# A change to a kernel

A Trainium2 kernel in Tile. Each change is traced through the code before it is run; then its result is given, and at the end why.

## The inputs

From the reference program:

~~~python
D_MODEL = 2048
BATCH = 1
SEQ = 256
DEPTH = 1
N_FOX_HEADS = 8
FOX_HEAD_DIM = D_MODEL // 16
FOX_WIDTH = N_FOX_HEADS * FOX_HEAD_DIM
N_MLSTM_HEADS = 4
MLSTM_V_DIM = D_MODEL // 8
MLSTM_QK_DIM = MLSTM_V_DIM // 2
MLSTM_WIDTH = N_MLSTM_HEADS * MLSTM_V_DIM
MLSTM_QK_WIDTH = N_MLSTM_HEADS * MLSTM_QK_DIM
MIX_WIDTH = FOX_WIDTH + MLSTM_WIDTH
CONV_WIDTH = 4
D_FF = ((8 * D_MODEL // 3 + 255) // 256) * 256
Q_BLOCK = 128
MLSTM_CHUNK = 64
N_ADA = 9
ALPHA = (2 * DEPTH) ** 0.25
BETA = (8 * DEPTH) ** -0.25
LN_EPS = 1e-5
COL_FOX_Q = 0
COL_FOX_K = COL_FOX_Q + FOX_WIDTH
COL_FOX_V = COL_FOX_K + FOX_WIDTH
COL_FOX_F = COL_FOX_V + FOX_WIDTH
COL_MLSTM_Q = COL_FOX_F + N_FOX_HEADS
COL_MLSTM_K = COL_MLSTM_Q + MLSTM_QK_WIDTH
COL_MLSTM_V = COL_MLSTM_K + MLSTM_QK_WIDTH
COL_MLSTM_I = COL_MLSTM_V + MLSTM_WIDTH
COL_MLSTM_F = COL_MLSTM_I + N_MLSTM_HEADS
COL_MLSTM_O = COL_MLSTM_F + N_MLSTM_HEADS
IN_WIDTH = COL_MLSTM_O + MLSTM_WIDTH
_drawn_inputs = setup_inputs
def setup_inputs(seed: int = 0) -> dict:
    key = jax.random.key(seed)
    ks = jax.random.split(key, 24)
    f32 = jnp.float32
    def nrm(k, shape, s):
        return jax.random.normal(k, shape, f32) * s
    D = D_MODEL
    return {
        'x': nrm(ks[0], (BATCH, SEQ, D), 1.0),
        'c': nrm(ks[1], (BATCH, D), 1.0),
        'w_ada': nrm(ks[2], (DEPTH, D, N_ADA * D), 0.1 * D ** -0.5),
        'b_ada': nrm(ks[3], (DEPTH, N_ADA * D), 0.01),
        'ffn1_w_in': nrm(ks[4], (DEPTH, D, 2 * D_FF), D ** -0.5),
        'ffn1_w_out': nrm(ks[5], (DEPTH, D_FF, D), BETA * D_FF ** -0.5),
        'ln1_g': 1.0 + nrm(ks[6], (DEPTH, D), 0.05),
        'ln1_b': nrm(ks[7], (DEPTH, D), 0.02),
        'w_in': nrm(ks[8], (DEPTH, D, IN_WIDTH), D ** -0.5),
        'fox_f_bias': jnp.linspace(1.0, 6.0, N_FOX_HEADS, dtype=f32)[None, :] + nrm(ks[9], (DEPTH, N_FOX_HEADS), 0.1),
        'mlstm_conv_w': nrm(ks[10], (DEPTH, CONV_WIDTH, 2 * MLSTM_QK_WIDTH), CONV_WIDTH ** -0.5),
        'mlstm_conv_b': nrm(ks[11], (DEPTH, 2 * MLSTM_QK_WIDTH), 0.02),
        'mlstm_i_bias': nrm(ks[12], (DEPTH, N_MLSTM_HEADS), 0.1),
        'mlstm_f_bias': jnp.linspace(3.0, 6.0, N_MLSTM_HEADS, dtype=f32)[None, :] + nrm(ks[13], (DEPTH, N_MLSTM_HEADS), 0.1),
        'mlstm_norm_g': 1.0 + nrm(ks[14], (DEPTH, MLSTM_WIDTH), 0.05),
        'w_out': nrm(ks[15], (DEPTH, MIX_WIDTH, D), BETA * MIX_WIDTH ** -0.5),
        'ln2_g': 1.0 + nrm(ks[16], (DEPTH, D), 0.05),
        'ln2_b': nrm(ks[17], (DEPTH, D), 0.02),
        'ffn2_w_in': nrm(ks[18], (DEPTH, D, 2 * D_FF), D ** -0.5),
        'ffn2_w_out': nrm(ks[19], (DEPTH, D_FF, D), BETA * D_FF ** -0.5),
        'ln3_g': 1.0 + nrm(ks[20], (DEPTH, D), 0.05),
        'ln3_b': nrm(ks[21], (DEPTH, D), 0.02),
    }
def setup_inputs(seed=0):
    import zlib
    import numpy as np
    out = dict(_drawn_inputs(seed))
    spreads = {}
    factors = {'b_ada': 5.098,
     'mlstm_conv_b': 7.331,
     'mlstm_i_bias': 200.0,
     'mlstm_norm_g': 6.076,
     'ln2_b': 2.802,
     'ln3_b': 2.772}
    for name, (base, spread) in spreads.items():
        noise = np.random.default_rng([zlib.crc32(name.encode()), seed]).standard_normal(out[name].shape)
        drawn = base * np.exp(spread * noise) if base else spread * noise
        out[name] = __import__('jax').numpy.asarray(drawn.astype(out[name].dtype))
    for name, factor in factors.items():
        out[name] = (out[name] * factor).astype(out[name].dtype)
    return out
~~~

## The kernel

This version passes the check below. Parts that the changes do not touch are left out, as marked.

~~~python
from contextlib import ExitStack
import concourse.bass as bass
import concourse.tile as tile
from concourse import mybir
from concourse._compat import with_exitstack
F32 = mybir.dt.float32
F32R = mybir.dt.float32r
AF = mybir.ActivationFunctionType
ALU = mybir.AluOpType
AX = mybir.AxisListType
PSUM = bass.MemoryType.PSUM
P = 128
T = 256
D = 2048
KD = D // P
DFF = 5632
KF = DFF // P
ALPHA = 2.0 ** 0.25
EPS = 1e-5
NFH = 8
NMH = 4
MV = 256
C_FQ, C_FK, C_FV = 0, 1024, 2048
C_MQ, C_MK, C_MV, C_MO = 3080, 3592, 4104, 5136
QK_SCALE = 128.0 ** -0.5
NEG = -1.0e30
class Rows:
    def __init__(self, sizes, tile_of):
        self.parts = []
        for i, n in enumerate(sizes):
            first = sum(sizes[:i])
            self.parts.append((first, first + n, tile_of(i, n)))
    def __getitem__(self, key):
        p, k, t = key
        a, b = (k.start, k.stop) if isinstance(k, slice) else (k, k + 1)
        first, tile_ = next((f, x) for f, e, x in self.parts if f <= a and b <= e)
        return tile_[p, slice(a - first, b - first) if isinstance(k, slice) else k - first, t]
@with_exitstack
def layer_kernel(
# ... lines 40 to 45 left out
):
    nc = tc.nc
    V, S, G_, PE, SP = nc.vector, nc.scalar, nc.gpsimd, nc.tensor, nc.sync
    cst = ctx.enter_context(tc.tile_pool(name="cst", bufs=1))
    wp = ctx.enter_context(tc.tile_pool(name="wp", bufs=1))
    def gap(pool, nbytes, name):
        pool.tile([P, nbytes // 4], F32, tag=name, name=name)
    wp.tile([P, 4, 520], F32, tag="raw", bufs=3, name="raw_place")
    gap(wp, 320, "gap_hi")
    wp.tile([P, 1024], F32R, tag="hi", bufs=6, name="hi_place")
    wp.tile([P, 10], F32, tag="sums", bufs=4, name="sums_place")
    wp.tile([P, 2, 3], F32, tag="nm", bufs=4, name="nm_place")
    wp.tile([P, 1024], F32R, tag="lo", bufs=6, name="lo_place")
    ap = ctx.enter_context(tc.tile_pool(name="ap", bufs=1))
    sm = ctx.enter_context(tc.tile_pool(name="sm", bufs=2))
    pm = ctx.enter_context(tc.tile_pool(name="pm", bufs=5, space=PSUM))
    pa = ctx.enter_context(tc.tile_pool(name="pa", bufs=3, space=PSUM))
    def mm_tile(name):
        return pm.tile([P, 512], F32, tag="mm", name=name)
    def aux_tile(name):
        return pa.tile([P, 512], F32, tag="aux", name=name)
    ident = cst.tile([P, P], F32, name="ident")
# ... lines 68 to 70 left out
    tri = ap.tile([P, 2 * P], F32, tag="ahi", name="tri")
# ... lines 72 to 74 left out
    trir = cst.tile([P, 2 * P], F32R, name="trir")
# ... lines 76 to 78 left out
    crow = ap.tile([KD, P], F32, tag="alo", name="crow")
    SP.dma_start(crow, c[0].rearrange("(k p) -> k p", p=P))
    res = cst.tile([P, 2, D], F32, name="res")
    for a in range(2):
        SP.dma_start(res[:, a, :], x[0, a * P:(a + 1) * P, :])
    csil = cst.tile([P, KD], F32, name="csil")
    cps = aux_tile("cps")
    PE.transpose(cps[:, :KD], crow, ident[:KD, :KD])
    S.activation(csil, cps[:, :KD], AF.Silu)
    bcol = cst.tile([P, 9, KD], F32, name="bcol")
    mhalf = cst.tile([P, 8], F32, name="mhalf")
    G_.memset(mhalf, -0.5)
    def load_bcol():
        brow = ap.tile([72, 2, P], F32, tag="ahi", name="brow")
        SP.dma_start(brow, b_ada[0].rearrange("(h r p) -> r h p", h=2, p=P))
        bps = aux_tile("bps")
        for i in range(2):
            PE.transpose(bps[:, i * 72:(i + 1) * 72], brow[:, i, :], ident[:72, :72])
        V.tensor_copy(bcol.rearrange("p v k -> p (v k)"), bps[:, :144])
        for v in (1, 4, 7):
            V.tensor_scalar_add(bcol[:, v, :], bcol[:, v, :], 1.0)
    gbias = cst.tile([P, 16], F32, name="gbias")
    hcol = cst.tile([P, 8, 6], F32, name="hcol")
    def load_mixer_smalls():
        hrow = ap.tile([6, 1024], F32, tag="acc", name="hrow")
# ... lines 104 to 114 left out
    def split(src, hi, lo):
        S.copy(hi, src)
        V.tensor_tensor(out=lo, in0=src, in1=hi.bitcast(F32), op=ALU.subtract)
    scsh = cst.tile([P, 9, KD], F32, name="scsh")
    gate = cst.tile([P, D], F32, name="gate")
    def pair_cols(v, j):
        return w_ada[0, :, v * D:(v + 2) * D].rearrange("k (v n) -> k v n", v=2)[:, :, j * 512:(j + 1) * 512]
    def ada_acc(acc, raw, k):
        if k == 0:
            V.tensor_scalar_mul(acc, raw, csil[:, k:k + 1])
        else:
            V.scalar_tensor_tensor(out=acc, in0=raw, scalar=csil[:, k:k + 1], in1=acc,
                                   op0=ALU.mult, op1=ALU.add)
    def ada_split(acc, tag):
        ahi = ap.tile([P, 512], F32R, tag="ahi", name=f"ahi{tag}")
        alo = ap.tile([P, 512], F32R, tag="alo", name=f"alo{tag}")
        split(acc, ahi, alo)
        return ahi, alo
    def ada_sum(parts, tag):
        bc = aux_tile(f"bc{tag}")
        for i in range(2):
            PE.matmul(bc, onesr, parts[i], start=i == 0, stop=i == 1)
        return bc
    def ada_pair(v, js):
        for j in js:
            src = pair_cols(v, j)
            acc = ap.tile([P, 2, 512], F32, tag="acc", name=f"acc{v}_{j}")
            for k in range(KD):
                raw = ap.tile([P, 2, 512], F32, tag="araw", bufs=2, name=f"ar{v}_{j}_{k}")
                SP.dma_start(raw, src[k * P:(k + 1) * P])
                ada_acc(acc, raw, k)
                yield
            for i in range(2):
                parts = ada_split(acc[:, i, :], f"{v}_{j}_{i}")
                for _ in range(2):
                    yield PAUSE
                bc = ada_sum(parts, f"{v}_{j}_{i}")
                dg = ap.tile([P, 4, P], F32, tag="alo", name=f"dg{v}_{j}_{i}")
                V.tensor_tensor(out=dg, in0=bc.rearrange("p (a b) -> p a b", b=P),
                                in1=ident.unsqueeze(1).to_broadcast([P, 4, P]), op=ALU.mult)
                V.tensor_reduce(out=scsh[:, v + i, j * 4:(j + 1) * 4], in_=dg, axis=AX.X, op=ALU.add)
            cs = scsh[:, v:v + 2, j * 4:(j + 1) * 4]
            V.tensor_tensor(out=cs, in0=cs, in1=bcol[:, v:v + 2, j * 4:(j + 1) * 4], op=ALU.add)
    def ada_gate(v, s):
        for j in range(2):
            c0 = v * D + j * 1024
            acc = ap.tile([P, 1024], F32, tag="acc", name=f"acc{v}_{j}")
            for k in range(KD):
                raw = ap.tile([P, 1024], F32, tag="araw", bufs=2, name=f"ar{v}_{j}_{k}")
                SP.dma_start(raw, w_ada[0, k * P:(k + 1) * P, c0:c0 + 1024])
                ada_acc(acc, raw, k)
                yield
            G_.dma_start(gate[:, j * 1024:(j + 1) * 1024], b_ada[0:1, c0:c0 + 1024].to_broadcast([P, 1024]))
            for i in range(2):
                parts = ada_split(acc[:, i * 512:(i + 1) * 512], f"{v}_{j}_{i}")
                for _ in range(2):
                    yield PAUSE
                bc = ada_sum(parts, f"{v}_{j}_{i}")
                gs = gate[:, j * 1024 + i * 512:j * 1024 + (i + 1) * 512]
                V.scalar_tensor_tensor(out=gs, in0=bc, scalar=1.0, in1=gs, op0=ALU.add, op1=ALU.add)
                if s != 1.0:
                    V.tensor_scalar_mul(gs, gs, s)
    ada_left = {}
    PAUSE = 1
    def ada_queue(*parts):
        def gen():
            for p in parts:
                yield from p
                parts_done[0] += 1
                yield PAUSE
        ada_left["g"] = gen()
    parts_done = [0]
    owed = [0]
    def pump(n):
        owed[0] += n
        while owed[0] >= 1:
            if next(ada_left["g"], 0) is PAUSE:
                break
            owed[0] -= 1
    def need(n):
        while parts_done[0] < n and next(ada_left["g"], 0) != 0:
            owed[0] = 0
    def inv_root(dst, vv):
        G_.tensor_tensor(out=dst, in0=vv, in1=mhalf[:, :vv.shape[-1]], op=ALU.pow)
    def together(*gens):
        gens = list(gens)
        while gens:
            gens = [g for g in gens if next(g, 0) is None]
    def row_std(mv, rs, st, tag):
        V.bn_aggr(mv, st)
        yield
        V.tensor_scalar_add(mv[:, 1:2], mv[:, 1:2], EPS)
        yield
        inv_root(rs, mv[:, 1:2])
        yield
    def small(n, tag, name):
        return (wp if tag == "sums" else sm).tile([P, n], F32, tag=tag, bufs=4, name=name)
    def stat_tile(tag):
        return sm.tile([P, 4, 6], F32, tag="st", bufs=6, name=f"st_{tag}")
    seq = [0]
    def ntag():
        seq[0] += 1
        return str(seq[0])
    def modulate_both(v, j, rs, xT):
        xf = npool.tile([P, 4, T], F32, tag="xf", name=f"xf{ntag()}")
        n = xf.rearrange("p k t -> p (k t)").rearrange("p (a n) -> p a n", a=2)
        for a in range(2):
            S.activation(n[:, a, :], res[:, a, j * 512:(j + 1) * 512], AF.Identity, bias=rs[a][:, 1:2],
                         scale=rs[a][:, 0:1])
        yield
        tps = [aux_tile(f"tp{ntag()}") for _ in range(2)]
        for q in range(4):
            for a in range(2):
                PE.transpose(tps[q // 2][:, (2 * (q % 2) + a) * P:(2 * (q % 2) + a + 1) * P],
                             n[:, a, q * P:(q + 1) * P], ident)
        yield
        for q in range(4):
            k = 4 * j + q
            S.activation(xf[:, q, :], tps[q // 2][:, (q % 2) * T:(q % 2 + 1) * T], AF.Identity,
                         bias=scsh[:, v, k:k + 1], scale=scsh[:, v + 1, k:k + 1])
            hi, lo = (x[:, k, :] for x in xT)
            S.copy(hi, xf[:, q, :])
            yield
            V.tensor_tensor(out=lo, in0=xf[:, q, :], in1=hi.bitcast(F32), op=ALU.subtract)
            yield
    def modulate_tile(v, a, k0, nk, rs, xT, xs=None, on_v=False):
        ts_ = slice(a * P, (a + 1) * P)
        n = npool.tile([P, nk * P], F32, tag="n", bufs=2, name=f"n_{ntag()}")
        r = res[:, a, k0 * P:(k0 + nk) * P]
        if on_v:
            V.tensor_scalar(out=n, in0=r, scalar1=rs[:, 0:1], scalar2=rs[:, 1:2], op0=ALU.mult, op1=ALU.add)
        else:
            S.activation(n, r, AF.Identity, bias=rs[:, 1:2], scale=rs[:, 0:1])
        tp = aux_tile(f"tp{ntag()}")
# ... lines 249 to 252 left out
        xf = npool.tile([P, nk, P], F32, tag="xf" if xs is None else "xe", bufs=2 if xs is None else 6,
                        name=f"xf{ntag()}")
        for q in range(nk):
            k = k0 + q
            if q % 2:
                V.tensor_scalar(out=xf[:, q, :], in0=tpv[:, q, :], scalar1=scsh[:, v + 1, k:k + 1],
                                scalar2=scsh[:, v, k:k + 1], op0=ALU.mult, op1=ALU.add)
            else:
                S.activation(xf[:, q, :], tpv[:, q, :], AF.Identity,
                             bias=scsh[:, v, k:k + 1], scale=scsh[:, v + 1, k:k + 1])
            if xs is not None:
                xs[a, k] = xf[:, q, :]
        yield
        hi, lo = (x[:, k0:k0 + nk, ts_] for x in xT)
        S.copy(hi, xf)
        yield V.tensor_tensor(out=lo, in0=xf, in1=hi.bitcast(F32), op=ALU.subtract)
    def new_xT(tag):
        return (xp.tile([P, KD, T], F32R, name=f"xhi_{tag}"), xp.tile([P, KD, T], F32R, name=f"xlo_{tag}"))
    def load_w(src, nk, w, name, place=None):
        raw = wp.tile([P, nk, w], F32, tag="raw", bufs=3, name=f"raw_{name}")
        SP.dma_start(raw, src.rearrange("(k p) n -> p k n", p=P))
        h = nk // 2 if nk * w <= 2048 else nk // 4
        for q in range(nk // h):
            if place:
                for k in range(q * h, q * h + h):
                    hi, lo = place(k)
                    split(raw[:, k, :], hi, lo)
                    yield k, hi, lo
                continue
            hi = wp.tile([P, h, w], F32R, tag="hi", bufs=6, name=f"hi_{name}{q}")
            lo = wp.tile([P, h, w], F32R, tag="lo", bufs=6, name=f"lo_{name}{q}")
            split(raw[:, q * h:(q + 1) * h, :], hi, lo)
            for kk in range(h):
                yield q * h + kk, hi[:, kk, :], lo[:, kk, :]
    def mm3(o, ah, al, bh, bl, start, stop):
        PE.matmul(o, ah, bh, start=start, stop=False)
        PE.matmul(o, ah, bl, start=False, stop=False)
        return PE.matmul(o, al, bh, start=False, stop=stop)
    def cols_form_a(src, c0, outs, xT, name, npump, halves=(0, 1)):
        xhi, xlo = xT
        for kh in halves:
            for k8, hi, lo in load_w(src[kh * 1024:(kh + 1) * 1024, c0:c0 + 256], 8, 256, f"{name}_{kh}"):
                k = kh * 8 + k8
                for f in range(2):
                    fs = slice(f * P, (f + 1) * P)
                    mm3(outs[f], hi[:, fs], lo[:, fs], xhi[:, k, :], xlo[:, k, :],
                        k == 8 * halves[0], k == 8 * halves[-1] + 7)
            npump()
    def ffn_in(w, xT, hT, j0, tag, npump):
        for j in range(j0, DFF // 256):
            ps = [mm_tile(f"gu_{tag}{j}_{f}") for f in range(2)]
            for gu in range(2):
                cols_form_a(w, gu * DFF + j * 256, [p[:, gu * T:(gu + 1) * T] for p in ps], xT,
                            f"{tag}i{j}_{gu}", npump)
            for f in range(2):
                sg = sm.tile([P, T], F32, tag="sg", bufs=2, name=f"sg_{tag}{j}_{f}")
                S.activation(sg, ps[f][:, :T], AF.Silu)
                V.tensor_tensor(out=hT[:, 2 * j + f, :], in0=sg, in1=ps[f][:, T:], op=ALU.mult)
    def out_proj(w, rows, nk, tag, npump, finish, before=None, turn=0, nheld=3, spare=None):
        st = [stat_tile(f"{tag}{a}") for a in range(2)]
        col = 0
        late = []
        def catch_up(n):
            while n and late:
                if next(late[0], 0) == 0:
                    late.pop(0)
                else:
                    n -= 1
        for width in (1024, 512, 512):
            nb, kn = width // 512, 2048 // width
            nu = nk // kn
            ps = {(a, b): mm_tile(f"o_{tag}{col}{a}{b}") for b in range(nb) for a in range(2)}
            lastg = col + width == D
            held, kept, last = [], [], []
            def products(a, args, w=512, k0=turn, k1=(turn - 1) % nk):
                ts_ = slice(a * P, (a + 1) * P)
                for c in range(0, 512, w):
                    for k, hh, hl, hi, lo in args:
                        for b in range(nb):
                            bs = slice(b * 512 + c, b * 512 + c + w)
                            mm = mm3(ps[a, b][:, c:c + w], hh[:, ts_], hl[:, ts_], hi[:, bs], lo[:, bs],
                                     k == k0, k == k1 and c + w == 512)
                return mm
            def last_products(a, w=512):
                if a == 0:
                    last.append(products(a, held, w))
                    return
                args = held[:-kn] + kept + held[-kn:]
                with tc.issue_after(last[0].ins):
                    products(a, args, w, args[0][0] if kept and nu == nheld + 1 else None, args[-1][0])
            def add_up(a, ps=ps, col=col, bs=range(nb), w=512):
                for b in bs:
                    c0 = col + b * 512
                    for c in range(0, 512, w):
                        cs = slice(c0 + c, c0 + c + w)
                        r, p = res[:, a, cs], ps[a, b][:, c:c + w]
                        V.tensor_tensor(out=p, in0=p, in1=gate[:, cs], op=ALU.mult)
                        yield
                        V.scalar_tensor_tensor(out=r, in0=r, scalar=ALPHA, in1=p, op0=ALU.mult, op1=ALU.add)
                        yield
                    V.bn_stats(st[a][:, c0 // 512, :], res[:, a, c0:c0 + 512])
                    yield
            for i in range(nu):
                u = (i + turn // kn) % nu
                hs = []
                if before:
                    before(u * kn)
                keep = spare and lastg and i == nu - nheld - 1
                place, rows_ = spare() if keep else (None, rows)
                for k in range(u * kn, u * kn + kn, 2):
                    hs += rows_(k)
                for kk, hi, lo in load_w(w[u * kn * P:(u + 1) * kn * P, col:col + width], kn, width,
                                         f"{tag}o{col}_{u}", place):
                    arg = (u * kn + kk, *hs[kk], hi, lo)
                    if keep:
                        products(0, [arg])
                        kept.append(arg)
                    elif lastg and i >= nu - nheld or not lastg and i == nu - 1:
                        held.append(arg)
                    else:
                        for a in range(2):
                            products(a, [arg])
                if not lastg and i == nu - 1:
                    late += [add_up(a, bs=(b,)) for b in range(nb) for a in range(2)]
                    products(0, held)
                    catch_up(2)
                    products(1, held)
                else:
                    catch_up(2)
                if not lastg or i < nu - 4:
                    npump()
            if lastg:
                catch_up(99)
                finish(last_products, add_up, st)
            else:
                col += width
    def ln_params(g, b, tag):
        lg = lnp.tile([P, D], F32, tag="lg", name=f"lg_{tag}")
        lb = lnp.tile([P, D], F32, tag="lb", name=f"lb_{tag}")
        SP.dma_start(lg, g.to_broadcast([P, D]))
        SP.dma_start(lb, b.to_broadcast([P, D]))
        return lg, lb
    def ln_affine(a, rs, mv, lgb, sums, sq):
        for h in range(2):
            cs = slice(h * (D // 2), (h + 1) * (D // 2))
            r = res[:, a, cs]
            V.scalar_tensor_tensor(out=r, in0=r, scalar=mv[:, 0:1], in1=lgb[0][:, cs],
                                   op0=ALU.subtract, op1=ALU.mult)
            yield
# ... lines 402 to 428 left out
    def boundary(products, add_up, st, lgb, v, tag, xT, entry, nk):
        mv, rs, sums, mr = ([small(n, t, f"{t}_{tag}{a}") for a in range(2)]
                            for n, t in ((2, "mv"), (1, "rs"), (10, "sums"), (2, "mr")))
        xs = {}
        sq = ap.tile([P, 1024], F32, tag="araw", bufs=2, name=f"sq_{tag}")
        with tc.manual_schedule(engines={mybir.EngineType.DVE}):
            products(0, 256)
            products(1)
            for _ in add_up(0, w=256):
                pass
            together(row_std(mv[0], rs[0], st[0], f"{tag}a0"))
            aff = [ln_affine(a, rs[a], mv[a], lgb, sums[a], sq) for a in range(2)]
            lns = [ln_stats(mr[a], sums[a], f"{tag}m{a}") for a in range(2)]
            for _ in aff[0]:
                pass
            together(lns[0])
            together(lns[0])
            m = [[modulate_tile(v, a, k, 2, mr[a], xT, xs if k < 6 else None, a + k == 0) for k in range(0, 8, 2)]
                 + [modulate_tile(v, a, k, 2, mr[a], xT) for k in range(8, nk, 2)] for a in range(2)]
            m0, m1 = m
            next(m0[0])
            next(m0[1])
            for _ in add_up(1):
                pass
            together(row_std(mv[1], rs[1], st[1], f"{tag}a1"))
            next(m0[0])
# ... lines 455 to 471 left out
            next(m1[2])
            for i in range(3, len(m0)):
                next(m0[i])
                next(m1[i])
# ... lines 476 to 480 left out
                for b in (m0[i], m1[i]):
                    next(entry, None)
                    last = next(b)
        return last, mr, xs
    def to_out(products, add_up, st, lgb):
        mv, rs = ([small(n, t, f"{t}_last{a}") for a in range(2)] for n, t in ((2, "mv"), (1, "rs")))
        with tc.manual_schedule(engines={mybir.EngineType.DVE}):
            products(0, 256)
            products(1, 256)
            def first(a, j):
                r = res[:, a, j * 1024:(j + 1) * 1024]
                V.scalar_tensor_tensor(out=r, in0=r, scalar=mv[a][:, 0:1], in1=lgb[0][:, j * 1024:(j + 1) * 1024],
                                       op0=ALU.subtract, op1=ALU.mult)
            def second(a, c0, c1):
                r = res[:, a, c0:c1]
                V.scalar_tensor_tensor(out=r, in0=r, scalar=rs[a], in1=lgb[1][:, c0:c1], op0=ALU.mult, op1=ALU.add)
                SP.dma_start(out[0, a * P:(a + 1) * P, c0:c1], r)
            for a in range(2):
                for _ in add_up(a, w=256):
                    pass
                together(row_std(mv[a], rs[a], st[a], f"last{a}"))
                for j in range(2):
                    first(a, j)
                if a:
                    second(0, 1536, 2048)
                    second(1, 0, 256)
                    second(1, 256, 512)
                for j in range(a, 3 + a):
                    second(a, j * 512, (j + 1) * 512)
    def cols_1024(raws, xs, split_, load, ps, xT, npump, u0, u1):
        for a in range(2):
            for u, raw in enumerate(raws):
                for q in range(2):
                    k = 2 * u + q
                    for b in range(2):
                        PE.matmul(ps[a, b], xs[a, k], raw(q, b), start=k == 2 * u0, stop=False)
        for u in range(u0 + len(raws), u1):
            for k, hi, lo in split_.get(u) or load(u):
                for a in range(2):
                    ts_ = slice(a * P, (a + 1) * P)
                    for b in range(2):
                        bs = slice(b * 512, (b + 1) * 512)
                        mm3(ps[a, b], xT[0][:, k, ts_], xT[1][:, k, ts_], hi[:, bs], lo[:, bs],
                            k == 2 * u0, k == 2 * u1 - 1)
            npump()
    def entry_of(load, got, u0, u1):
        for u in range(u0, u1):
            got[u] = []
            for item in load(u):
                got[u].append(item)
                yield
    R_F, R_IN, R_OUT, R_MX, R_A, R_B = 1.25, 1.2, 1, 1.42, .9, .6
    NP = 2
    right = dict(side="right")
    def at(rate):
        return lambda: pump(rate)
    hp = tc.alloc_tile_pool(name="hp1", bufs=1)
    hT = Rows([8, 8, 4, KF - 20], lambda i, n: hp.tile([P, n, T], F32, tag=f"hT{i}", name=f"hT1_{i}"))
    h0 = [hp.tile([P, 2, T], F32R, name=f"h0_{i}") for i in range(2)]
    xp = tc.alloc_tile_pool(name="xp1", bufs=1, **right)
    npool = tc.alloc_tile_pool(name="np1", bufs=1, **right)
    xT = new_xT("f1")
    W1 = ffn1_w_in[0]
    def first_ada(j, ws=iter(())):
        src = pair_cols(0, j)
        if j % 2:
            acc = ap.tile([P, 2, 512], F32, tag="acc", name=f"acc0_{j}")
        else:
            acc = gate[:, :1024].rearrange("p (v n) -> p v n", v=2)
        for kk in range(8):
            if kk % 3 == 2:
                raws = []
                for h in range(2):
                    k = 2 * kk + h
                    raw = ap.tile([P, 2, 512], F32, tag="araw", bufs=2, name=f"ar0_{j}_{k}")
                    SP.dma_start(raw, src[k * P:(k + 1) * P])
                    raws.append(raw)
            else:
                raw = wp.tile([P, 2, 2, 512], F32, tag="raw", bufs=3, name=f"ar0_{j}_{kk}")
                for h in range(2):
                    k = 2 * kk + h
                    SP.dma_start(raw[:, h], src[k * P:(k + 1) * P])
                raws = [raw[:, h] for h in range(2)]
            for h in range(2):
                k = 2 * kk + h
                if k < KD - 1:
                    ada_acc(acc, raws[h], k)
                else:
                    for b in range(2):
                        bs = slice(b * 256, (b + 1) * 256)
                        ada_acc(acc[:, :, bs], raws[h][:, :, bs], k)
            if kk == 5:
                mb = modulate_both(0, j, rs0, xT)
            if kk in (5, 6):
                next(mb)
            yield
        cps = aux_tile(f"cp{j}"), mm_tile(f"cq{j}")
        def column(q):
            cp = cps[q % 2][:, q:q + 2]
            for v in range(2):
                PE.matmul(cp[:, v:v + 1], acc[:, v, q * P:(q + 1) * P], ones[:, 0:1], start=True, stop=True)
            k = 4 * j + q
            V.tensor_tensor(out=scsh[:, 0:2, k:k + 1], in0=cp.unsqueeze(2), in1=bcol[:, 0:2, k:k + 1], op=ALU.add)
        column(0)
        next(mb)
        column(1)
        next(mb)
        next(mb)
        column(2)
        next(ws, None)
        next(mb)
        column(3)
        next(mb)
        next(ws, None)
        for _ in mb:
            pass
        yield
    NS = 12
    def first_part(f0, f1):
        if f0 < KF:
            return hT[:, f0:f1, :]
        return gate[:, 1024 + (f0 - KF) * T:1024 + (f1 - KF) * T].rearrange("p (f t) -> p f t", t=T)
    def first_w(j, i):
        c0 = (i % 2) * DFF + i // 2 * 512
        for k, hi, lo in load_w(W1[j * 512:(j + 1) * 512, c0:c0 + 512], 4, 512, f"s{j}_{i}"):
            yield 4 * j + k, hi, lo
    def first_in(j, i, ws):
# ... lines 608 to 610 left out
        for h in range(2):
            for k, hi, lo in ws:
                for b, ps in enumerate(pss):
                    fs = slice((2 * b + h) * P, (2 * b + h + 1) * P)
                    mm3(ps[:, h * T:(h + 1) * T], hi[:, fs], lo[:, fs], xT[0][:, k, :], xT[1][:, k, :],
                        k == 4 * j, k == 4 * j + 3)
        for b, ps in enumerate(pss):
            f0 = 2 * NS * gu + 4 * q + 2 * b
            part = first_part(f0, f0 + 2).rearrange("p f t -> p (f t)")
            if j == 0:
                S.copy(part, ps)
            else:
                V.tensor_tensor(out=part, in0=part, in1=ps, op=ALU.add)
            if j == 3 and gu:
                for f in range(f0, f0 + 2):
                    sg = sm.tile([P, T], F32, tag="sg", bufs=2, name=f"sgs{f}")
# ... lines 627 to 629 left out
    def ws_halves():
        it = first_w(0, 0)
        for _ in range(2):
            ws.extend(next(it) for _ in range(2))
            yield
# ... lines 635 to 653 left out
    for j in range(4):
        fa = first_ada(j + 1) if j < 3 else load_mixer_smalls()
        for i in range(NS):
            first_in(j, i, ws if i + j == 0 else first_w(j, i))
            for _ in range(i not in (4, 9, 11)):
                next(fa, 0)
            if j == 3 and i > 2:
                pump(R_F)
    npool.release()
    ffn_in(W1, xT, hT, NS, "f1", at(R_IN))
    xp.release()
    lnp = tc.alloc_tile_pool(name="ln1", bufs=1, **right)
    lgb = ln_params(ln1_g, ln1_b, "1")
    for t in ("hhi", "hlo"):
        lnp.tile([P, 2, T], F32R, tag=t, bufs=6, name=f"{t}_place")
    gap(lnp, 320, "gap_h")
    need(1)
    W = w_in[0]
    def mo_raw(u):
        raw = wp.tile([P, 2, 1024], F32, tag="raw", bufs=3, name=f"raw_mo{u}")
        SP.dma_start(raw, W[u * 256:(u + 1) * 256, C_MO:C_MO + 1024].rearrange("(k p) n -> p k n", p=P))
        return lambda q, b: raw[:, q, b * 512:(b + 1) * 512]
    def mo_load(u):
        for k, hi, lo in load_w(W[u * 256:(u + 1) * 256, C_MO:C_MO + 1024], 2, 1024, f"mo_{u}"):
            yield 2 * u + k, hi, lo
    ent = {}
    def finish1(products, add_up, st):
        need(2)
        hp.release()
        ent["xp"] = tc.alloc_tile_pool(name="xp2", bufs=1)
        gap(ent["xp"], 544, "gap_x")
        ent["np"] = tc.alloc_tile_pool(name="np2", bufs=1)
        ent["f"] = (products, add_up, st)
    def h_rows(k):
        if first:
            hhi, hlo = first.pop()
        else:
            hhi = lnp.tile([P, 2, T], F32R, tag="hhi", bufs=6, name=f"hh{ntag()}")
            hlo = lnp.tile([P, 2, T], F32R, tag="hlo", bufs=6, name=f"hl{ntag()}")
        split(hT[:, k:k + 2, :], hhi, hlo)
        return [(hhi[:, q, :], hlo[:, q, :]) for q in range(2)]
    first = [h0]
    def spare1():
        ws = [hp.tile([P, 4, 512], F32R, tag=f"hT{i}", name=f"kept{i}") for i in range(2)]
        hs = hp.tile([P, 4, T], F32R, tag="hT2", name="kept2")
        free = [h0, (hs[:, 0:2, :], hs[:, 2:4, :])]
        def rows_(k):
            hi, lo = free.pop(0)
            split(hT[:, k:k + 2, :], hi, lo)
            return [(hi[:, q, :], lo[:, q, :]) for q in range(2)]
        return lambda k: (ws[0][:, k, :], ws[1][:, k, :]), rows_
    out_proj(ffn1_w_out[0], h_rows, KF, "f1", at(R_OUT), finish1, spare=spare1)
    xp, npool = ent["xp"], ent["np"]
    xT = new_xT("mx")
    raws = [mo_raw(u) for u in range(3)]
    mow = {}
    fence, _, xs = boundary(*ent["f"], lgb, 3, "1", xT, entry_of(mo_load, mow, 3, 6), KD)
    lnp.release()
    mps = {(a, b): mm_tile(f"mo{a}{b}") for a in range(2) for b in range(2)}
    with tc.issue_after(fence.ins):
        cols_1024(raws, xs, mow, mo_load, mps, xT, at(R_MX), 0, 8)
    npool.release()
    xhi, xlo = xT
    mx = tc.alloc_tile_pool(name="mx", bufs=1, **right)
    yF = mx.tile([P, NFH, T], F32, tag="yF", name="yF")
    def m_tile(name, dt=F32):
        return mx.tile([P, 2, MV + 2], dt, tag="m", bufs=9, name=name)
    yM = [m_tile(f"yM{h}") for h in range(NMH)]
    og = [m_tile(f"og{h}") for h in range(NMH)]
    mask2 = mx.tile([P, 2 * P], F32, name="mask2")
# ... lines 724 to 728 left out
    def advance(n):
        for g in list(side):
            if n == 0:
                break
            got = next(g, 0)
            if got == 0:
                side.remove(g)
            n -= got is not True
    def until(names):
        while not done.issuperset(names):
            advance(NP)
    def step():
        pump(R_MX)
        advance(NP)
    def wait(names):
        while not done.issuperset(names):
            yield True
    def cols_form_b(c0, col, ws, use, name):
        ps = {(a, b): mm_tile(f"b_{name}{col}{a}{b}") for b in range(len(ws)) for a in range(2)}
        cb = [sum(ws[:b]) for b in range(len(ws) + 1)]
        for u in range(4):
            for k4, hi, lo in load_w(W[u * 512:(u + 1) * 512, c0 + col:c0 + col + cb[-1]], 4, cb[-1],
                                     f"{name}{col}_{u}"):
                k = u * 4 + k4
                for a in range(2):
                    ts_ = slice(a * P, (a + 1) * P)
                    for b in range(len(ws)):
                        bs = slice(cb[b], cb[b + 1])
                        mm3(ps[a, b][:, :ws[b]], xhi[:, k, ts_], xlo[:, k, ts_], hi[:, bs], lo[:, bs],
                            k == 0, k == KD - 1)
            step()
        for b in range(len(ws)):
            for a in range(2):
                use(col + cb[b], a, ps[a, b], ws[b])
    def log_sigmoid(dst, src):
        ab = sm.tile([P, 2, 12], F32, tag="ab", bufs=1, name="ab")
        V.scalar_tensor_tensor(out=ab, in0=src, scalar=-1.0, in1=src, op0=ALU.mult, op1=ALU.max)
        S.activation(ab, ab, AF.Exp, scale=-1.0)
        S.activation(ab, ab, AF.Ln, bias=1.0)
        V.tensor_scalar_min(dst, src, 0.0)
        V.tensor_tensor(out=dst, in0=dst, in1=ab, op=ALU.subtract)
    def cumsum_col(dst, lf, n, tag):
        ps = aux_tile(f"cc_{tag}")
        PE.matmul(ps[:, 0:n], triu1[:, :P], lf[:, 0, :], start=True, stop=True)
        PE.matmul(ps[:, n:2 * n], ones, lf[:, 0, :], start=True, stop=False)
        PE.matmul(ps[:, n:2 * n], triu1[:, :P], lf[:, 1, :], start=False, stop=True)
        V.tensor_copy(dst, ps[:, :2 * n].rearrange("p (a n) -> p a n", a=2))
    def form_a_pair(ca, cb, name):
        ps = [mm_tile(f"pr_{name}{i}") for i in range(2)]
        cols_form_a(W, ca, [p[:, :T] for p in ps], xT, f"{name}a", step)
        cols_form_a(W, cb, [p[:, T:] for p in ps], xT, f"{name}b", step)
        return ps
    gz = mx.tile([P, 2, 16], F32, name="gz")
    def use_fv(col, a, ps, w):
        wv = min(w, 1024 - col)
        S.copy(yF[:, col // P:(col + wv) // P, a * P:(a + 1) * P], ps[:, :wv].rearrange("p (h n) -> p h n", n=P))
        if wv < w:
            V.tensor_tensor(out=gz[:, a, 0:8], in0=ps[:, wv:w], in1=gbias[:, 0:8], op=ALU.add)
    lg = mx.tile([P, 2, 12], F32, name="lg")
    ccol = mx.tile([P, 2, 12], F32, name="ccol")
    fcol, mcol = ccol[:, :, 0:8], ccol[:, :, 8:12]
    nfrow = [mx.tile([8, T], F32R, name=f"nfrow{i}") for i in range(2)]
    rowsel = mx.tile([8, 8], F32R, name="rowsel")
    V.tensor_copy(rowsel, ident[:8, :8])
    def fox_head(qs, h):
        yield from wait(["gates"])
        lps = aux_tile(f"lps{h}")
        s = mx.tile([P, 3 * P], F32, tag="s", bufs=2, name=f"s{h}")
        nm = wp.tile([P, 2, 3], F32, tag="nm", bufs=4, name=f"nm{h}")
# ... lines 798 to 818 left out
        if h in (2, 3):
            pT = mx.tile([P, 2, T + 4], F32, tag="u", bufs=2, name=f"pT{h}").rearrange("p a t -> p (a t)")
        else:
            pT = mx.tile([P, 3 * P], F32, tag="pT", bufs=2, name=f"pT{h}")
# ... lines 823 to 834 left out
    def use_mv(col, a, ps, w):
        wv = min(w, 1024 - col)
        for i in range(0, wv, MV):
            S.copy(yM[(col + i) // MV][:, a, :MV], ps[:, i:i + MV])
        if wv < w:
            V.tensor_tensor(out=gz[:, a, 12:16], in0=ps[:, wv:wv + 4], in1=gbias[:, 8:12], op=ALU.add)
            V.tensor_tensor(out=gz[:, a, 8:12], in0=ps[:, wv + 4:w], in1=gbias[:, 12:16], op=ALU.add)
    acol = mx.tile([P, 2, 4], F32, name="acol")
    nacol = mx.tile([P, 2, 4], F32, name="nacol")
    em = mx.tile([P, 2, 4], F32, name="em")
    ng = [mx.tile([4, T], F32R, name=f"ng{i}") for i in range(2)]
    gp = [mx.tile([4, P + T], F32, name=f"gp{i}") for i in range(2)]
# ... lines 847 to 850 left out
        ps = aux_tile("frow")
# ... lines 852 to 870 left out
        for _ in range(3):
# ... lines 872 to 894 left out
    ss = mx.tile([P, 2, NMH], F32, name="ss")
    def hm(h):
        return yM[h][:, :, :MV]
    def mlstm_head(o, h):
# ... lines 899 to 902 left out
        dm = mx.tile([P, T + P], F32, tag="dm", bufs=2, name=f"dm{h}")
# ... lines 904 to 920 left out
        for tt in range(2):
            dn = sm.tile([P, 2], F32, tag="dn", bufs=4, name=f"dn{h}{tt}")
# ... lines 923 to 930 left out
    rr = mx.tile([P, 8], F32, name="rr")
    def mlstm_rms():
        yield from wait([f"head{h}" for h in range(NMH)])
        V.tensor_scalar(out=ss, in0=ss, scalar1=1.0 / MV, scalar2=EPS, op0=ALU.mult, op1=ALU.add)
        inv_root(rr, ss.rearrange("p a n -> p (a n)"))
        done.add("rms")
        yield
# ... lines 938 to 962 left out
    cols_form_b(C_MV, 512, [256, 264], use_mv, "mv")
    side.append(gates())
    cols_form_b(C_MV, 0, [512], use_mv, "mv")
    def new_qk(name, before):
        until(before)
        return mx.tile([P, 2, T], F32, tag="qk", bufs=4, name=name)
    for j in range(2):
        ps = form_a_pair(C_MQ + j * 256, C_MK + j * 256, f"m{j}")
# ... lines 971 to 973 left out
        for i in range(2):
            u = mx.tile([P, 2, T + 4], F32, tag="u", bufs=2, name=f"u_{j}_{i}")
            V.memset(u[:, :, 0:4], 0.0)
            S.copy(u[:, :, 4:], ps[i].rearrange("p (a t) -> p a t", a=2))
            us.append(u)
            os_.append(new_qk(f"o_{2 * j + i}", ()))
        side.append(conv_heads(us, os_, 2 * j))
        side += [mlstm_head(o, 2 * j + i) for i, o in enumerate(os_)]
    side.append(mlstm_rms())
    side += [mlstm_out(h) for h in range(NMH)]
    for j in (2, 3, 0, 1):
        ps = form_a_pair(C_FQ + j * 256, C_FK + j * 256, f"f{j}")
        for i in range(2):
            h = 2 * j + i
            qs = new_qk(f"qs{h}", [f"o{h - 4}" if h >= 4 else f"qs{h + 4}"])
            S.mul(qs[:, 0, :], ps[i][:, :T], QK_SCALE)
            S.copy(qs[:, 1, :], ps[i][:, T:])
            side.append(fox_head(qs, h))
    cols_form_b(C_FV, 0, [512], use_fv, "fv")
    done.add("fv0")
    xp.release()
    lnp = tc.alloc_tile_pool(name="ln2", bufs=1)
    lgb = ln_params(ln2_g, ln2_b, "2")
    def before(k):
        until([f"row{i}" for i in (k, k + 1)])
        if k == 2:
            need(4)
    gap(lnp, 224, "gap_y")
    yhi, ylo = (lnp.tile([P, NFH, T], F32R, name=f"y{i}") for i in ("hi", "lo"))
    def y_rows(k):
        if k >= 8:
            return [m_parts[(k - 8) // 2, b] for b in range(2)]
        hi, lo = yhi[:, k:k + 2, :], ylo[:, k:k + 2, :]
        if f"parts{k}" not in done:
            split(yF[:, k:k + 2, :], hi, lo)
            done.add(f"parts{k}")
        return [(hi[:, q, :], lo[:, q, :]) for q in range(2)]
    W2 = ffn2_w_in[0]
    def gu_raw(u):
        raw = wp.tile([P, 2, 2, 512], F32, tag="raw", bufs=3, name=f"raw_gu{u}")
        src = W2[u * 256:(u + 1) * 256, :].rearrange("k (g n) -> k g n", g=2)[:, :, :512]
        for k in range(2):
            SP.dma_start(raw[:, k], src[k * P:(k + 1) * P])
        return lambda q, b: raw[:, q, b, :]
    def gu_load(u):
        raw = gu_raw(u)
        for k in range(2):
            hi = wp.tile([P, 1024], F32R, tag="hi", bufs=6, name=f"hi_gu{u}{k}")
            lo = wp.tile([P, 1024], F32R, tag="lo", bufs=6, name=f"lo_gu{u}{k}")
            for b in range(2):
                split(raw(k, b), hi[:, b * 512:(b + 1) * 512], lo[:, b * 512:(b + 1) * 512])
            yield 2 * u + k, hi, lo
    def finish2(products, add_up, st):
        mx.release()
        ent["xp"] = tc.alloc_tile_pool(name="xp3", bufs=1, **right)
        ent["np"] = tc.alloc_tile_pool(name="np3", bufs=1, **right)
        ent["f"] = (products, add_up, st)
    def spare2():
        los = [mx.tile([P, 512], F32R, tag="qk", bufs=4, name=f"lo_kept{k}") for k in range(4)]
        his = mx.tile([P, 4, 512], F32R, tag="yF", name="hi_kept")
        return lambda k: (his[:, k, :], los[k]), y_rows
    out_proj(w_out[0], y_rows, KD, "mx", step, finish2, before, 4, 3, spare2)
    xp, npool = ent["xp"], ent["np"]
    xT = new_xT("f2")
    raws = [gu_raw(u) for u in range(3)]
    guw = {}
    fence, mr2, xs = boundary(*ent["f"], lgb, 6, "2", xT, entry_of(gu_load, guw, 3, 4), 8)
    lnp.release()
    gups = {(a, g): mm_tile(f"ge{g}{a}") for a in range(2) for g in range(2)}
    with tc.issue_after(fence.ins):
        cols_1024(raws, xs, guw, gu_load, gups, xT, at(R_A), 0, 4)
    npool.release()
    hp = tc.alloc_tile_pool(name="hp2", bufs=1)
    hT = hp.tile([P, KF, T], F32, name="hT2")
    first.append([hp.tile([P, 2, T], F32R, name=f"h1_{i}") for i in range(2)])
    npool = tc.alloc_tile_pool(name="np4", bufs=1, **right)
    def part(a, g):
        i = 36 + 4 * a + 2 * g
        return hT[:, i:i + 2, :].rearrange("p f t -> p (f t)")
    for a in range(2):
        for g in range(2):
            S.copy(part(a, g), gups[a, g])
    def half_in(j, kh, tag):
        ps = [mm_tile(f"{tag}{j}_{f}") for f in range(2)]
        for gu in range(2):
            cols_form_a(W2, gu * DFF + j * 256, [p[:, gu * T:(gu + 1) * T] for p in ps], xT,
                        f"{tag}{j}_{gu}", at(R_B if kh else R_A), (kh,))
        return ps
    for j in range(2, 10):
        if j == 8:
            for _ in mb:
                pass
        if j in (7, 9):
            need(5 if j == 7 else 6)
            mb = modulate_both(6, 2 if j == 7 else 3, mr2, xT)
            next(mb)
        ps = half_in(j, 0, "fh")
        for f in range(2):
            i = 2 * j + f
            S.copy(hT[:, i, :], ps[f][:, :T])
            S.copy(hT[:, i + 16, :], ps[f][:, T:])
    for _ in mb:
        pass
    gups = {(a, g): mm_tile(f"gf{g}{a}") for a in range(2) for g in range(2)}
    cols_1024([], {}, {}, gu_load, gups, xT, at(R_B), 4, 8)
    for a in range(2):
        for g in range(2):
            V.tensor_tensor(out=part(a, g), in0=part(a, g), in1=gups[a, g], op=ALU.add)
        S.activation(part(a, 0), part(a, 0), AF.Silu)
        V.tensor_tensor(out=part(a, 0), in0=part(a, 0), in1=part(a, 1), op=ALU.mult)
    for j in range(2, 10):
        ps = half_in(j, 1, "fs")
        if j == 2:
            for a in range(2):
                tp = aux_tile(f"tpe{a}")
                for q in range(4):
                    PE.transpose(tp[:, q * P:(q + 1) * P], part(a, 0)[:, q * P:(q + 1) * P], ident)
                S.copy(hT[:, 0:4, a * P:(a + 1) * P], tp.rearrange("p (k t) -> p k t", k=4))
        for f in range(2):
            i = 2 * j + f
# ... lines 1094 to 1096 left out
            sg = sm.tile([P, T], F32, tag="sg", bufs=2, name=f"sgf{i}")
            S.activation(sg, g, AF.Silu)
            V.tensor_tensor(out=g, in0=sg, in1=u, op=ALU.mult)
    npool.release()
    ffn_in(W2, xT, hT, 10, "f2", at(R_B))
    need(7)
    xp.release()
    lnp = tc.alloc_tile_pool(name="ln3", bufs=1, **right)
    lgb = ln_params(ln3_g, ln3_b, "3")
    for t in ("hhi", "hlo"):
        lnp.tile([P, 2, T], F32R, tag=t, bufs=6, name=f"{t}_place")
    gap(lnp, 320, "gap_h")
    def finish3(products, add_up, st):
        to_out(products, add_up, st, lgb)
    out_proj(ffn2_w_out[0], h_rows, KF, "f2", at(R_B), finish3)
    hp.release()
    lnp.release()
_INS = ['x', 'c', 'w_ada', 'b_ada', 'ffn1_w_in', 'ffn1_w_out', 'ln1_g', 'ln1_b', 'w_in', 'fox_f_bias',
        'mlstm_conv_w', 'mlstm_conv_b', 'mlstm_i_bias', 'mlstm_f_bias', 'mlstm_norm_g', 'w_out',
        'ln2_g', 'ln2_b', 'ffn2_w_in', 'ffn2_w_out', 'ln3_g', 'ln3_b']
_OUTS = [((1, 256, 2048), 'float32')]
def kernel(**inputs):
# ... lines 1119 to 1125 left out
    for name in _INS:
        a = _np.ascontiguousarray(inputs[name])
        arrays[f"in_{name}_dram"] = a
        args.append(nc.dram_tensor(f"in_{name}_dram", a.shape, _mybir.dt.from_np(a.dtype), kind="ExternalInput").ap())
    for i, (shape, dtype) in enumerate(_OUTS):
        dt = _mybir.dt.from_np(_np.dtype(dtype))
        args.append(nc.dram_tensor(f"out_{i}_dram", shape, dt, kind="ExternalOutput").ap())
# ... lines 1133 to 1137 left out
~~~

## The check

Each version is built for the chip and then run in the instruction-level simulator with its race detector on. The run must end, and the outputs must be finite and agree with the reference within bounds. A version can fail by a data race, a semaphore race, a deadlock, NaN or inf, wrong values, a read of memory that it has not written, or a refusal by the build. The simulator fills memory that was never written with NaN and refuses most reads of bytes that still belong to an earlier tile. Tile gives a tile its slot at its first write; tiles of one tag take their slots in the order in which the code first writes them, while other ready work may be reordered; a deadlock over slots is found when the kernel is built. The race detector takes semaphore waits and drains, with what follows from them, as order. Queue order serves between TensorE's matmuls and transposes, except in the row-tile case below; on another engine it does not order a compute instruction's write after an earlier compute instruction's read, whatever the distance. It also counts as data races, when nothing orders them, two engines on one PSUM bank and 32-partition quadrant, reads included; two matmuls from different row tiles of one tiling mode into one bank and quadrant; and two Pool instructions in which different Q7 cores both read or both write the same 16 partitions, the cores being counted from each operand's start partition. A wait on an engine's compute instruction covers its earlier compute instructions. Most reads of SBUF or PSUM bytes last written under another tensor's name are refused, padding included.

## Change 1, to the kernel above

~~~diff
--- before.py
+++ after.py
@@ -142,8 +142,8 @@
             for k in range(KD):
                 raw = ap.tile([P, 2, 512], F32, tag="araw", bufs=2, name=f"ar{v}_{j}_{k}")
                 SP.dma_start(raw, src[k * P:(k + 1) * P])
-                ada_acc(acc, raw, k)
-                yield
+                landing.append((acc, raw, k))
+                yield PAUSE if k == KD - 1 else None
             for i in range(2):
                 parts = ada_split(acc[:, i, :], f"{v}_{j}_{i}")
                 for _ in range(2):
@@ -162,8 +162,8 @@
             for k in range(KD):
                 raw = ap.tile([P, 1024], F32, tag="araw", bufs=2, name=f"ar{v}_{j}_{k}")
                 SP.dma_start(raw, w_ada[0, k * P:(k + 1) * P, c0:c0 + 1024])
-                ada_acc(acc, raw, k)
-                yield
+                landing.append((acc, raw, k))
+                yield PAUSE if k == KD - 1 else None
             G_.dma_start(gate[:, j * 1024:(j + 1) * 1024], b_ada[0:1, c0:c0 + 1024].to_broadcast([P, 1024]))
             for i in range(2):
                 parts = ada_split(acc[:, i * 512:(i + 1) * 512], f"{v}_{j}_{i}")
@@ -185,14 +185,20 @@
         ada_left["g"] = gen()
     parts_done = [0]
     owed = [0]
+    landing = []
+    def add_landed():
+        while landing:
+            ada_acc(*landing.pop(0))
     def pump(n):
+        add_landed()
         owed[0] += n
-        while owed[0] >= 1:
+        while owed[0] >= 1 and len(landing) < 2:
             if next(ada_left["g"], 0) is PAUSE:
                 break
             owed[0] -= 1
     def need(n):
         while parts_done[0] < n and next(ada_left["g"], 0) != 0:
+            add_landed()
             owed[0] = 0
     def inv_root(dst, vv):
         G_.tensor_tensor(out=dst, in0=vv, in1=mhalf[:, :vv.shape[-1]], op=ALU.pow)
@@ -377,12 +383,15 @@
                     products(0, held)
                     catch_up(2)
                     products(1, held)
-                else:
+                elif nu > 4:
                     catch_up(2)
+                elif not lastg:
+                    catch_up(3)
                 if not lastg or i < nu - 4:
                     npump()
             if lastg:
                 catch_up(99)
+                add_landed()
                 finish(last_products, add_up, st)
             else:
                 col += width
@@ -507,7 +516,7 @@
                     second(1, 256, 512)
                 for j in range(a, 3 + a):
                     second(a, j * 512, (j + 1) * 512)
-    def cols_1024(raws, xs, split_, load, ps, xT, npump, u0, u1):
+    def cols_1024(raws, xs, split_, load, ps, xT, npump, u0, u1, before=None):
         for a in range(2):
             for u, raw in enumerate(raws):
                 for q in range(2):
@@ -515,6 +524,8 @@
                     for b in range(2):
                         PE.matmul(ps[a, b], xs[a, k], raw(q, b), start=k == 2 * u0, stop=False)
         for u in range(u0 + len(raws), u1):
+            if before:
+                before(u)
             for k, hi, lo in split_.get(u) or load(u):
                 for a in range(2):
                     ts_ = slice(a * P, (a + 1) * P)
@@ -1063,19 +1074,26 @@
         if j == 8:
             for _ in mb:
                 pass
-        if j in (7, 9):
-            need(5 if j == 7 else 6)
-            mb = modulate_both(6, 2 if j == 7 else 3, mr2, xT)
+        if j == 7:
+            need(5)
+            mb = modulate_both(6, 2, mr2, xT)
             next(mb)
         ps = half_in(j, 0, "fh")
         for f in range(2):
             i = 2 * j + f
             S.copy(hT[:, i, :], ps[f][:, :T])
             S.copy(hT[:, i + 16, :], ps[f][:, T:])
-    for _ in mb:
-        pass
+    def last_features(u):
+        if u == 5:
+            need(6)
+            mb.append(modulate_both(6, 3, mr2, xT))
+            next(mb[0])
+        if u == 6:
+            for _ in mb[0]:
+                pass
+    mb = []
     gups = {(a, g): mm_tile(f"gf{g}{a}") for a in range(2) for g in range(2)}
-    cols_1024([], {}, {}, gu_load, gups, xT, at(R_B), 4, 8)
+    cols_1024([], {}, {}, gu_load, gups, xT, at(R_B), 4, 8, last_features)
     for a in range(2):
         for g in range(2):
             V.tensor_tensor(out=part(a, g), in0=part(a, g), in1=gups[a, g], op=ALU.add)
~~~

### Trace

1. The diff in order.
- `ada_pair`, `ada_gate`: `ada_acc` becomes `landing.append(...)`, and the last k yields `PAUSE` (tags araw with 2 slots, acc with 1).
- `landing` and `add_landed` are new; `pump` drains first and stops at two pending; `need` drains after each `next`.
- `out_proj`: `catch_up(2)` only for nu > 4, `catch_up(3)` for nu = 4 before the last group, `add_landed()` before `finish` (PSUM tag mm).
- `cols_1024`: new `before(u)`.
- FFN 2: `need(6)` and the features of k = 12..15 move from j = 9 into `last_features` (xT, tags xf and aux).

2. Slots of araw. Can a third raw be issued while two are unread? `pump` begins with `add_landed()`, and `len(landing) < 2` stops after two loads. Loads k = 0, 1 in one trip are read at the start of the next, before the DMA of k = 2 is traced. The data wait stays Tile's. Each accumulate is in list order, so k = 0 initialises acc. Closed for `pump`.

3. The split after k = 15. `yield PAUSE if k == KD - 1` breaks out of `pump`; the next `pump` runs `add_landed()` and only then resumes at `ada_split`. All 16 terms are in acc. Closed for `pump`.

4. `need` is different: it calls `next` first and drains afterwards. If it entered with k = 15 pending, the split would precede the last addition; with two raws pending, a third load would be traced ahead of their reads. So each entry must be counted. The queue construction is in left-out lines; the uses of `need` are consistent with gate 2, pair 3 (four j), gate 5, pair 6 j = 0..1, pair 6 j = 2, pair 6 j = 3, gate 8. The counts below rest on that inferred order.

5. `need(1)`. There are 9 pumps at 1.25 (j = 3, i = 3..11), then 10·2·2 = 40 at 1.2. Loads: k0, k1, k2, then k3 with k4 at pump 4; k15 at pump 13. Pumps 14–17 pause for the splits; pump 18 starts the second half with owed 7.05. k15 comes at pump 26, pauses at 27–30, and `parts_done` becomes 1 at pump 31. Pump 49 leaves pair 3, j = 1, at k11. At `need(1)` the first operand `parts_done[0] < n` is false, so `next` is not called. Closed.

6. `need(2)`, in `finish1`. Out-projection 1 pumps 22 + 11 + 7 = 40 times at 1. Continuing, j = 1 ends its loads at pump 51, j = 2 at 66, j = 3 at 81; part 2 is done at 86; pumps 87–89 load k0..k5 of gate 5. `add_landed()` then empties the list, so `need(2)` meets no pending raw and is also a no-op. Gate 5 has written only acc, since the DMA into `gate` comes after k15; the old gate is intact for the final `add_up`. `sq` takes an araw slot after all raws were read. Closed.

7. `need(4)`. `before(k)` sees k = 2 only in the 1024-wide group: kn = 2, nu = 8, turn 4, u = (i + 2) % 8, so i = 7. Printed pumps at 1.42 before it: 5 in `cols_1024`, 8 for mv, 8 for the m pairs, 16 for the fox pairs, 4 for fv, 7 in this projection: 48, plus 4 if the unprinted second fv block is a `cols_form_b`. Gate 5 finishes at the 22nd, pair 6 j = 0..1 at the 47th. The call at 48 or 52 is therefore a no-op even with raws pending. Closed, with a margin of at least one pump.

8. Rest of out-projection 2 gives 1 + 4 pumps. Taking 52, part 5 loads k15 at pump 55 and has split half 0 by 57; `add_landed()` precedes `finish2`. The entry phase gives pump 58, j = 2..6 gives 59–68. Part 5 is done at 60, k14 and k15 of part 6 are issued at 68. `need(5)` at j = 7 therefore enters with k15 pending; would it step wrongly? `parts_done` is 5, so it does not step. With four fewer pumps the count is 64, still past 60. Closed.

9. `need(6)` at u = 5. j = 7..9 gives pumps 69–74 and u = 4 gives 75. Part 6 splits from 69 and ends at 73, so it is a no-op. With four fewer pumps the position is 71: `landing` is empty and `need` safely finishes the splits. Closed both ways.

10. Feature order. `cols_1024` reads k = 2u, 2u + 1: u = 4, 5 reads 8..11, made by `modulate_both(6, 2, ...)` and drained at j = 8. Features 12..15 are drained at u = 6 before its matmuls. The earlier `half_in(..., 0, ...)` reads only k = 0..7. `mb = []` precedes the call that uses the closure. xf has one slot, whose earlier readers finished in the j = 8 drain; the generator's two aux tiles are allocated and read within u = 6, from three slots. `npool` is released later. Closed.

11. `need(7)`: gate 8 starts at pump 74; its second half reaches k11 near pump 94, and 48 pumps at 0.6 follow, adding 28.8 owed against 4 loads and five pauses. It is finished before `need(7)`. Exhaustion returns 0, which is not `PAUSE`. Closed.

12. `catch_up` with nu = 4. The 1024 group leaves four generators of three steps, 12 in all; its own `catch_up(2)` leaves 10. The first 512 group runs 3·3 = 9, then at i = 3 two more: the tenth and the first step of the new `add_up(0)`. That is traced after `products(0, held)`, whose last k is 3 = k1, the stop matmul of that bank. `products(1, held)` uses another tile. Does the last group find mm slots without a `catch_up`? All four 1024-wide tiles have had their reads traced, with five slots in the tag, so three are available; the remaining five steps run at `catch_up(99)`, before the manual DVE schedule. Bank order between TensorE and VectorE is the semaphores Tile derives; the Trainium skill's PSUM page requires that guard per bank and quadrant, and these go through tracked tiles. Closed.

13. Weighing. No fault was met. The riskiest access is `ada_split` reading acc when resumed from `need` with a pending k15; `while parts_done[0] < n` closes it at 1, 4, 5, 6 and 7 by count, and `add_landed()` before `finish` at 2. The remaining doubt is the unprinted queue order and step count. The forecast is a pass.

Verdict before the run: it passes the check (chance of passing: 86 in 100).

### Result

The version passed the check. It also gave the right result on a Trainium2 chip.

## Why change 1 passed

A near version deadlocked:

~~~text
DeadlockException: Deadlock detected!
Tile raw_mo_3_8370 (needed by I-8371, InstDMACopy from kernel.py::279) is waiting for a slot of tag 'raw' of pool 'wp' (bufs=3); all of that tag's slots are held by raw_mo0_8107, raw_mo1_8109, raw_mo2_8111.
Tile sq_1_8121 (needed by I-8256, InstActivation from kernel.py::416) is waiting for a slot of tag 'araw' of pool 'ap' (bufs=2); all of that tag's slots are held by ar6_0_4_8010, ar6_0_5_8012.
If the tiles on a line above must be live at the same time, raise bufs= for their tag or give some of them another tag.
  line 1150, in kernel: with _tile.TileContext(nc) as tc:
~~~

From that version to this one:

~~~diff
--- before.py
+++ after.py
@@ -392,4 +392,5 @@
             if lastg:
                 catch_up(99)
+                add_landed()
                 finish(last_products, add_up, st)
             else:
~~~

The place that could most easily break is the slot of `sq` in `boundary`, tag `araw`, two slots. Of the 40 pumps in FFN 1's output projection, the last three load k0 to k5 of a new part, so k4 and k5 are still in `landing` when the projection ends. `add_landed()` before `finish` traces their `ada_acc` reads first, so both slots can be released before `sq` is written.

The near version lacks that one line. `need(2)` is already satisfied and drains nothing, so the two reads are traced only at the next `pump`, in `cols_1024`, after the whole of `boundary`. The message agrees: `sq_1_8121` waits while `ar6_0_4_8010` and `ar6_0_5_8012` hold both slots. `raw_mo_3_8370` waits on `raw_mo0` to `raw_mo2`, whose readers in `cols_1024` need what `boundary` produces. The late reads cannot be moved ahead: that `pump` is traced inside `with tc.issue_after(fence.ins)`, `fence` is the last VectorE instruction of `boundary`, and `ada_acc` runs on VectorE, so the reads queue behind `fence`. That `fence` in turn needs the work on `sq`, through `sums` and `mr`, rests in part on left-out lines; `tc.manual_schedule` may also hold the order, and the message names neither.

The deciding rule, from the code and the message: a slot is free only after every reader of its tile, and these readers were traced behind the tile that needs the slot, where `issue_after` queues them behind `fence`. The near version gave no program for a chip; this version passed on one.

The trace in hindsight. Step 6 decided it: it counts k0..k5, then has `add_landed()` free both araw slots before `sq`. Recounted, 22 + 11 + 7 = 40 pumps end there, and the message's indices 4 and 5 agree.

False: step 4, "gate 5, pair 6 j = 0..1"; step 6, "k0..k5 of gate 5" and "Gate 5 has written only acc"; step 7, "Gate 5 finishes at the 22nd, pair 6 j = 0..1 at the 47th". The message names `ar6_0_4`, so pair 6, j = 0, comes next. Gate 5 then likely ends at the 47th pump; both parts have 32 loads, so the totals stand.

Steps 4 to 9 and 11 rested on the unprinted queue order, and the pump numbers of 8, 9 and 11 also on a second fv block. The pass settles the mm slots of step 12.

To carry over. When reads of a loaded tile are deferred to a list, check that the list is drained in the code before another tile of the same tag is written while the pending tiles hold all its slots, above all where `issue_after` queues the later code behind that tile's work and where a satisfied `need` drains nothing.
